# A change to a kernel

A Trainium2 kernel in raw Bass. Each change is traced through the code before it is run; then its result is given, and at the end why.

## The inputs

From the reference program:

~~~python
D_MODEL = 1024
BATCH = 1
SEQ = 2048
DEPTH = 1
N_META = 16
MLA_HEADS = 4
QK_NOPE_DIM = 128
QK_ROPE_DIM = 64
QK_HEAD_DIM = QK_NOPE_DIM + QK_ROPE_DIM
V_HEAD_DIM = 128
Q_LORA_RANK = 256
KV_LORA_RANK = 256
ROPE_THETA = 10000.0
Q_BLOCK = 128
DN_HEADS = 4
DN_HEAD_DIM = 128
DN_WIDTH = DN_HEADS * DN_HEAD_DIM
DN_CONV_WIDTH = 4
DN_CHUNK = 64
MIX_WIDTH = MLA_HEADS * V_HEAD_DIM + DN_WIDTH
IN_COLS = Q_LORA_RANK + KV_LORA_RANK + QK_ROPE_DIM + 3 * DN_WIDTH + DN_WIDTH + 2 * DN_HEADS
D_FF = 2816
FFN_CONV_WIDTH = 3
NORM_EPS = 1e-6
kernel_name = "hymba_mla_gdn_convglu_layer"
_drawn_inputs = setup_inputs
def setup_inputs(seed: int = 0) -> dict:
    key = jax.random.key(seed)
    ks = jax.random.split(key, 26)
    f32 = jnp.float32
    nrm = lambda k, shape, scale: jax.random.normal(k, shape, f32) * scale
    gain = lambda k, shape: 1.0 + 0.02 * jax.random.normal(k, shape, f32)
    Ld = DEPTH
    dt = jnp.exp(jax.random.uniform(ks[14], (Ld, DN_HEADS), f32, math.log(1e-3), math.log(1e-1)))
    return {
        "x": nrm(ks[0], (BATCH, SEQ, D_MODEL), 1.0),
        "meta_tokens": nrm(ks[1], (N_META, D_MODEL), 1.0),
        "attn_norm_w": gain(ks[2], (Ld, D_MODEL)),
        "w_in": nrm(ks[3], (Ld, D_MODEL, IN_COLS), D_MODEL ** -0.5),
        "q_a_norm_w": gain(ks[4], (Ld, Q_LORA_RANK)),
        "w_q_b": nrm(ks[5], (Ld, Q_LORA_RANK, MLA_HEADS * QK_HEAD_DIM), Q_LORA_RANK ** -0.5),
        "kv_a_norm_w": gain(ks[6], (Ld, KV_LORA_RANK)),
        "w_kv_b": nrm(ks[7], (Ld, KV_LORA_RANK, MLA_HEADS * (QK_NOPE_DIM + V_HEAD_DIM)), KV_LORA_RANK ** -0.5),
        "q_norm_w": gain(ks[8], (Ld, QK_HEAD_DIM)),
        "k_norm_w": gain(ks[9], (Ld, QK_HEAD_DIM)),
        "mla_out_norm_w": gain(ks[10], (Ld, V_HEAD_DIM)),
        "dn_conv_w": nrm(ks[11], (Ld, DN_CONV_WIDTH, 3 * DN_WIDTH), DN_CONV_WIDTH ** -0.5),
        "dn_A_log": jnp.log(jax.random.uniform(ks[12], (Ld, DN_HEADS), f32, 1.0, 16.0)),
        "dn_dt_bias": dt + jnp.log(-jnp.expm1(-dt)),
        "dn_out_norm_w": gain(ks[13], (Ld, DN_HEAD_DIM)),
        "w_out": nrm(ks[15], (Ld, MIX_WIDTH, D_MODEL), MIX_WIDTH ** -0.5),
        "ffn_norm_w": gain(ks[16], (Ld, D_MODEL)),
        "w_gate": nrm(ks[17], (Ld, D_MODEL, D_FF), D_MODEL ** -0.5),
        "w_up": nrm(ks[18], (Ld, D_MODEL, D_FF), D_MODEL ** -0.5),
        "ffn_conv_w": nrm(ks[19], (Ld, FFN_CONV_WIDTH, D_FF), FFN_CONV_WIDTH ** -0.5),
        "ffn_conv_b": nrm(ks[20], (Ld, D_FF), 0.01),
        "w_down": nrm(ks[21], (Ld, D_FF, D_MODEL), D_FF ** -0.5),
    }
def setup_inputs(seed=0):
    import zlib
    import numpy as np
    out = dict(_drawn_inputs(seed))
    spreads = {}
    factors = {'q_a_norm_w': 4.972,
     'kv_a_norm_w': 2.909,
     'q_norm_w': 4.541,
     'k_norm_w': 4.69,
     'mla_out_norm_w': 11.256,
     'dn_out_norm_w': 21.721,
     'ffn_norm_w': 4.694,
     'ffn_conv_b': 27.318}
    for name, (base, spread) in spreads.items():
        noise = np.random.default_rng([zlib.crc32(name.encode()), seed]).standard_normal(out[name].shape)
        drawn = base * np.exp(spread * noise) if base else spread * noise
        out[name] = __import__('jax').numpy.asarray(drawn.astype(out[name].dtype))
    for name, factor in factors.items():
        out[name] = (out[name] * factor).astype(out[name].dtype)
    return out
~~~

## The kernel

This version passes the check below. Parts that the changes do not touch are left out, as marked.

~~~python
from contextlib import ExitStack
import numpy as np
import concourse.bass as bass
from concourse import mybir
F32 = mybir.dt.float32
F32R = mybir.dt.float32r
ALU = mybir.AluOpType
ACT = mybir.ActivationFunctionType
AX = mybir.AxisListType
P = 128
SEQ = 2048
N_META = 16
L = N_META + SEQ
TILES = -(-L // P)
LP = TILES * P
D = 1024
KD = D // P
HEADS = 4
NOPE, ROPE, VD = 128, 64, 128
# ... lines 20 to 23 left out
CHUNK = 64
DN_PAD = (-N_META) % CHUNK
# ... lines 26 to 30 left out
TOKW = 2 * LORA + DNW + ROPE + 2 * HEADS
# ... lines 32 to 34 left out
def tiles(eng, n, front, mid, back=None):
    def at(t):
        return (t, t % 2, t // 2)
    def step(t, nxt, prev):
        if nxt is not None and front:
            front(*nxt)
        if mid:
            mid(*t)
        if prev is not None and back:
            back(*prev)
    if front:
        front(*at(0))
    step(at(0), at(1), None)
    turns = (n - 2) // 2
    with eng.Fori(0, turns) as p:
        even, odd, even2, odd2 = (2 * p, 0, p), (2 * p + 1, 1, p), (2 * p + 2, 0, p + 1), (2 * p + 3, 1, p + 1)
        step(odd, even2, even)
        step(even2, odd2, odd)
    for t in range(2 * turns + 1, n):
        step(at(t), at(t + 1) if t + 1 < n else None, at(t - 1))
    if back:
        back(*at(n - 1))
def steps(eng, n, *parts):
    first, last = min(o for o, _ in parts), max(o for o, _ in parts)
    start = 1 - first + (1 - first) % 2
    def single(t):
        for o, part in parts:
            if 0 <= t + o < n:
                part(t + o, (t + o) % 2, (t + o) // 2)
    for t in range(-last, start):
        single(t)
    turns = (n - 1 - last - start) // 2
    with eng.Fori(0, turns) as p:
        for i in range(2):
            for o, part in parts:
                t = start + i + o
                part(2 * p + t, t % 2, p + t // 2)
    for t in range(start + 2 * turns, n - first):
        single(t)
# ... lines 74 to 84 left out
def f(ap):
    return ap.bitcast(F32)
# ... lines 87 to 91 left out
def stage_project(nc, A, S):
    with ExitStack() as ctx:
        r = Room(nc, ctx, "pj")
        w_hi = r.sb("w_hi", [P, KD, TOKW], F32R)
        w_lo = r.sb("w_lo", [P, KD, TOKW], F32R)
        w_raw = [r.sb(f"w_raw{i}", [P, TOKW]) for i in range(2)]
# ... lines 98 to 102 left out
        u_hi = [r.sb(f"u_hi{i}", [P, KD, P], F32R) for i in range(2)]
        u_lo = [r.sb(f"u_lo{i}", [P, KD, P], F32R) for i in range(2)]
# ... lines 105 to 107 left out
        pT = r.ps("pT", [P, KD, P])
        pP = [r.ps(f"pP{i}", [P, 3, 512]) for i in range(2)]
        w_loaded, w_half, w_ready = r.sems("w_loaded"), r.sem("w_half"), r.sem("w_ready")
        consts, id_made, head_loaded = r.sem("consts"), r.sem("id_made"), r.sem("head_loaded")
        x_loaded, x_sum, x_root, x_inv = r.sems("x_loaded"), r.sems("x_sum"), r.sems("x_root"), r.sems("x_inv")
        xn_ready, turned, hi_ready, u_ready = r.sems("xn_ready"), r.sems("turned"), r.sems("hi_ready"), r.sem("u_ready")
        projected, tok_ready = r.sems("projected"), r.sems("tok_ready")
# ... lines 115 to 117 left out
        def _(sp):
            sp.dma_start(gain[:, :], A["attn_norm_w"][0:1, :].to_broadcast([P, D])).then_inc(consts, 16)
            def load(t, s, u):
                sp.wait_ge(xn_ready[s], u)
                if isinstance(t, int) and t == 0:
                    sp.dma_start(xt[0][0:N_META, :], A["meta_tokens"]).then_inc(head_loaded, 16)
                    sp.dma_start(xt[0][N_META:P, :], A["x"][0, 0:P - N_META, :]).then_inc(x_loaded[0], 16)
                elif isinstance(t, int) and t == TILES - 1:
                    sp.dma_start(xt[s][0:L % P, :], A["x"][0, SEQ - L % P:SEQ, :]).then_inc(x_loaded[s], 16)
                else:
                    sp.dma_start(xt[s][:, :], A["x"][0, bass.ds(t * P - N_META, P), :]).then_inc(x_loaded[s], 16)
            def weights():
                for k in range(KD):
                    if k >= 2:
                        sp.wait_ge(w_ready, k - 1)
                    rows = slice(k * P, k * P + P)
                    w = A["w_in"][0, rows, :]
                    for to, of, n in ((0, 0, 2 * LORA), (2 * LORA, C_Z, DNW), (2 * LORA + DNW, C_KPE, ROPE),
# ... lines 136 to 144 stand in the diff
        def _(pool):
            make_identity(pool, ident, id_made)
            def store(t, s, u):
                cols = bass.ds(t * P, P)
                pool.wait_ge(u_ready, t + 1)
                pool.dma_start(S["uT"][0, :, :, cols], f(u_hi[s][:, :, :])).then_inc(u_stored[s], 16)
                pool.dma_start(S["uT"][1, :, :, cols], f(u_lo[s][:, :, :])).then_inc(u_stored[s], 16)
                pool.wait_ge(tok_ready[s], u + 1)
                pool.dma_start(S["tok"][cols, :], tok[s][:, :]).then_inc(tok_stored[s], 16)
            tiles(pool, TILES, None, store)
            for s in range(2):
                pool.wait_ge(u_stored[s], 32 * ((TILES + 1 - s) // 2))
                pool.wait_ge(tok_stored[s], 16 * ((TILES + 1 - s) // 2))
        @block.scalar
        def _(act):
            def split(k):
                act.wait_ge(w_loaded[k % 2], 64 * (k // 2 + 1))
                act.activation(w_hi[:, k, :], w_raw[k % 2][:, :], ACT.Copy).then_inc(w_half, 1)
            def front(t, s, u):
                if isinstance(t, int) and t == 0:
                    act.wait_ge(head_loaded, 16)
                    act.wait_ge(consts, 17)
                act.wait_ge(x_loaded[s], 16 * (u + 1))
                act.activation(junk[:, :], xt[s][:, :], ACT.Square, accum_out=ss[s][:, 0:1]).then_inc(x_sum[s], 1)
# ... lines 169 to 181 stand in the diff
                act.activation(tok[s][:, 0:1024].rearrange("p (b n) -> p b n", b=2), pP[s][:, 0:2, :], ACT.Copy)
                act.activation(tok[s][:, 1024:TOKW], pP[s][:, 2, 0:TOKW - 1024], ACT.Copy).then_inc(tok_ready[s], 1)
            tiles(act, TILES, front, mid, back)
        @block.vector
        def _(dve):
            dve.memset(eps[:, :], EPS).then_inc(consts, 1)
            dve.wait_ge(consts, 17)
            def front(t, s, u):
                dve.wait_ge(x_root[s], u + 1)
                dve.reciprocal(ss[s][:, 2:3], ss[s][:, 1:2]).then_inc(x_inv[s], 1)
                dve.wait_ge(x_inv[s], u + 1)
# ... lines 193 to 207 stand in the diff
            pe.wait_ge(id_made, 2)
            def turn(t, s, u):
                pe.wait_ge(xn_ready[s], u + 1)
                pe.wait_ge(u_ready, t)
                for k in range(KD):
                    m = pe.transpose(pT[:, k, :], xn[s][:, k * P:k * P + P], ident[:, :])
                m.then_inc(turned[s], 1)
            def multiply(t, s, u):
                pe.wait_ge(u_ready, t + 1)
                pe.wait_ge(tok_ready[s], u)
                for k in range(KD):
                    if isinstance(t, int) and t == 0:
                        pe.wait_ge(w_ready, k + 1)
                    for n_pass, (a, b) in enumerate(((u_hi, w_hi), (u_hi, w_lo), (u_lo, w_hi))):
                        for bank, lo, n in ((0, 0, 512), (1, 512, 512), (2, 1024, TOKW - 1024)):
# ... lines 223 to 229 stand in the diff
        QW, KVW = HEADS * QK, HEADS * (NOPE + VD)
        w_raw = r.sb("w_raw", [P, 2, QW + KVW])
        w_hi = r.sb("w_hi", [P, 2, QW + KVW], F32R)
        w_lo = r.sb("w_lo", [P, 2, QW + KVW], F32R)
        ident = r.sb("ident", [P, P])
        eps = r.sb("eps", [P, 1])
# ... lines 236 to 266 left out
        consts, id_made, w_loaded = r.sem("consts"), r.sem("id_made"), r.sem("w_loaded")
        w_half, w_ready = r.sem("w_half"), r.sem("w_ready")
# ... lines 269 to 271 left out
        multiplied, q_out, kv_out = r.sems("multiplied"), r.sems("q_out"), r.sems("kv_out")
        squares, sums, sums_all, roots, inverses = r.sems("squares"), r.sems("sums"), r.sems("sums_all"), r.sems("roots"), r.sems("inverses")
        scaled, pool_step, q_rotated, k_turned, k_rotated = r.sems("scaled"), r.sem("pool_step"), r.sems("q_rotated"), r.sems("k_turned"), r.sems("k_rotated")
        turned, qx_ready, kx_ready, stored, v_stored = r.sems("turned"), r.sems("qx_ready"), r.sems("kx_ready"), r.sems("stored"), r.sems("v_stored")
        block = ctx.enter_context(nc.Block())
        @block.sync
        def _(sp):
            sp.dma_start(w_raw[:, :, 0:QW], A["w_q_b"][0].rearrange("(k p) n -> p k n", p=P)).then_inc(w_loaded, 16)
            sp.dma_start(w_raw[:, :, QW:], A["w_kv_b"][0].rearrange("(k p) n -> p k n", p=P)).then_inc(w_loaded, 16)
# ... lines 281 to 286 left out
            def load(t, s, u):
                rows = bass.ds(t * P, P)
                sp.wait_ge(latn_ready[s], u)
                sp.wait_ge(w_loaded, 32)
                sp.dma_start(lat[s][:, :], S["tok"][rows, 0:2 * LORA]).then_inc(loaded[s], 16)
                sp.dma_start(kpe[s][:, :], S["tok"][rows, 2 * LORA + DNW:2 * LORA + DNW + ROPE]).then_inc(loaded[s], 16)
            def load_tables(t, s, u):
                sp.wait_ge(k_rotated[s], u)
                sp.wait_ge(w_loaded, 32)
                sp.dma_start(trig[s][:, :, :], A["rope"][bass.ds(t * P, P), :, :]).then_inc(trig_loaded[s], 16)
            def store(t, s, u):
# ... lines 298 to 300 left out
                sp.wait_ge(w_loaded, 32)
                for x, to in ((qx, S["qT"]), (kx, S["kT"])):
                    sp.dma_start(to[:, 0:NOPE, cols].rearrange("h d t -> d h t"), x[s][:, 0:4, :]).then_inc(stored[s], 16)
                    for odd in range(2):
                        rows = slice(odd * ROPE, odd * ROPE + ROPE)
                        heads = to.rearrange("(g o) d t -> o g d t", o=2)[odd]
                        sp.dma_start(heads[:, NOPE:QK, cols].rearrange("g d t -> d g t"),
                                     x[s][rows, 4:6, :]).then_inc(stored[s], 16)
                sp.dma_start(S["v"][:, :, bass.ds(t, 1), :].rearrange("h p j d -> p (h j) d"), kv[s][:, :, NOPE:]).then_inc(v_stored[s], 16)
            steps(sp, TILES, (2, load), (1, load_tables), (-1, store))
            for s in range(2):
                sp.wait_ge(stored[s], 96 * ((TILES + 1 - s) // 2))
                sp.wait_ge(v_stored[s], 16 * ((TILES + 1 - s) // 2))
        @block.gpsimd
        def _(pool):
# ... lines 316 to 318 left out
            def rotate(t, s, u):
# ... lines 320 to 336 left out
                pool.tensor_tensor(kturn[:, 0:HALF], kprod[:, 0, :], kprod[:, 1, :], ALU.subtract)
                pool.tensor_tensor(kturn[:, HALF:], kprod[:, 2, :], kprod[:, 3, :], ALU.add).then_inc(k_turned[s], 1)
                pool.wait_ge(turned[s], u)
                pool.tensor_tensor(qrope[s][:, :, 0:HALF], qprod[:, 0, :, :], qprod[:, 1, :, :], ALU.subtract)
# ... lines 341 to 346 left out
            tiles(pool, TILES, None, rotate)
        @block.scalar
        def _(act):
            act.wait_ge(w_loaded, 32)
            act.activation(w_hi[:, :, :], w_raw[:, :, :], ACT.Copy).then_inc(w_half, 1)
# ... lines 352 to 363 left out
            def latents_hi(t, s, u):
                act.wait_ge(lat_turned[s], u + 1)
                act.wait_ge(multiplied[s], u)
                act.activation(l_hi[s][:, :, :], pL[:, :, :], ACT.Copy).then_inc(l_hi_ready[s], 1)
            def heads(t, s, u):
                act.wait_ge(multiplied[s], u + 1)
                act.wait_ge(scaled[s], u)
                act.wait_ge(v_stored[s], 16 * u)
                act.activation(q[s][:, :, :].rearrange("p h d -> p (h d)"), pQ[:, 0:QW], ACT.Copy).then_inc(q_out[s], 1)
                act.activation(kv[s][:, :, :].rearrange("p h d -> p (h d)"), pKV[:, :], ACT.Copy).then_inc(kv_out[s], 1)
# ... lines 374 to 382 left out
            def out(t, s, u):
                act.wait_ge(turned[s], u + 1)
                act.wait_ge(stored[s], 96 * u)
                act.activation(qx[s][:, 0:4, :], pX[:, 0, :, :], ACT.Copy, scale=nope_gain[:, 0:1])
                act.activation(qx[s][:, 4:6, :], pX[:, 2, 0:2, :], ACT.Copy).then_inc(qx_ready[s], 1)
            steps(act, TILES, (1, latents), (0, heads), (1, latents_hi), (0, head_roots), (-1, out))
        @block.vector
        def _(dve):
            dve.memset(eps[:, :], EPS).then_inc(consts, 1)
            dve.wait_ge(w_half, 1)
            dve.tensor_tensor(w_lo[:, :, :], w_raw[:, :, :], f(w_hi[:, :, :]), ALU.subtract).then_inc(w_ready, 1)
# ... lines 394 to 405 left out
            def latents_lo(t, s, u):
                dve.wait_ge(l_hi_ready[s], u + 1)
                dve.tensor_tensor(l_lo[s][:, :, :], pL[:, :, :], f(l_hi[s][:, :, :]), ALU.subtract).then_inc(l_ready[s], 1)
# ... lines 409 to 415 left out
            def scale(t, s, u):
# ... lines 417 to 419 left out
                dve.wait_ge(turned[s], u)
# ... lines 421 to 430 left out
            steps(dve, TILES, (1, latents), (0, heads), (1, latents_lo), (0, scale), (-1, out))
        @block.tensor
        def _(pe):
# ... lines 434 to 440 left out
            def heads(t, s, u):
                if isinstance(t, int) and t == 0:
                    pe.wait_ge(w_ready, 1)
                pe.wait_ge(l_ready[s], u + 1)
                pe.wait_ge(kv_out[1 - s], u + s)
                for to, w0, n, k0 in ((pQ[:, 0:512], 0, 512, 0), (pQ[:, 512:QW], 512, QW - 512, 0),
                                      (pKV[:, 0:512], QW, 512, 2), (pKV[:, 512:1024], QW + 512, 512, 2)):
                    for k in range(2):
                        for n_pass, (a, b) in enumerate(((l_hi, w_hi), (l_hi, w_lo), (l_lo, w_hi))):
                            m = pe.matmul(to, a[s][:, k0 + k, :], b[:, k, w0:w0 + n],
                                          start=(k == 0 and n_pass == 0), stop=(k == 1 and n_pass == 2))
                m.then_inc(multiplied[s], 1)
            def out(t, s, u):
# ... lines 454 to 463 left out
                m.then_inc(turned[s], 1)
            steps(pe, TILES, (0, heads), (1, latents), (-1, out))
def stage_conv(nc, A, S):
    with ExitStack() as ctx:
# ... lines 468 to 473 left out
        REST = YW - FULL * P
        u_hi = r.sb("u_hi", [P, KD, L], F32R)
        u_lo = r.sb("u_lo", [P, KD, L], F32R)
        w_raw = [r.sb(f"w_raw{i}", [P, KD, P]) for i in range(2)]
        w_hi = [r.sb(f"w_hi{i}", [P, KD, P], F32R) for i in range(2)]
        w_lo = [r.sb(f"w_lo{i}", [P, KD, P], F32R) for i in range(2)]
# ... lines 480 to 486 left out
        pT = [r.ps(f"pT{i}", [P, 4, P]) for i in range(2)]
        consts, id_made, taps_turned, zeroed = r.sem("consts"), r.sem("id_made"), r.sem("taps_turned"), r.sem("zeroed")
        taps_ready, u_loaded = r.sem("taps_ready"), r.sems("u_loaded", NG)
        w_loaded, w_half, w_ready = r.sems("w_loaded"), r.sems("w_half"), r.sems("w_ready")
        product, raw_out, conv_step = r.sems("product"), r.sems("raw_out", NG), r.sem("conv_step")
        convolved, active, turned = r.sems("convolved"), r.sems("active"), r.sems("turned")
# ... lines 493 to 497 left out
        def _(sp):
            sp.dma_start(taps_in[:, :], A["dn_conv_w"][0].rearrange("j (m p) -> (j m) p", p=P)).then_inc(consts, 16)
            def load(t, s, u):
                sp.wait_ge(w_ready[s], u)
                sp.wait_ge(consts, 16)
                sp.dma_start(w_raw[s][:, :, :], A["w_in"][0].rearrange("(k p) n -> p k n", p=P)[
                    :, :, bass.ds(C_QKV + t * P, P)]).then_inc(w_loaded[s], 16)
                if isinstance(t, int) and t == 0:
                    for g in range(NG):
                        part = slice(g * CG * N, (g + 1) * CG * N)
                        for k in range(KD):
                            sp.dma_start(f(u_hi[:, k, part]), S["uT"][0, :, k, part]).then_inc(u_loaded[g], 16)
                            sp.dma_start(f(u_lo[:, k, part]), S["uT"][1, :, k, part]).then_inc(u_loaded[g], 16)
# ... lines 511 to 525 left out
        def _(act):
            def split(t, s, u):
                act.wait_ge(w_loaded[s], 16 * (u + 1))
                act.wait_ge(product[s], NG * u)
                act.activation(w_hi[s][:, :, :], w_raw[s][:, :, :], ACT.Copy).then_inc(w_half[s], 1)
            def out(t, s, u):
                for g in range(NG):
# ... lines 533 to 535 left out
                    act.activation(raw[:, o:o + CG * N].rearrange("p (c n) -> p c n", c=CG),
                                   pG[g][:, :, 0:N], ACT.Copy).then_inc(raw_out[g], 1)
# ... lines 538 to 540 left out
            def copy(t, s, u):
                act.wait_ge(stored, 32 * t)
                for q, blocks in QUADS[0::2]:
                    act.wait_ge(turned[s], len(QUADS) * u + q + 1)
                    if q == len(QUADS) - 1:
                        act.wait_ge(out_dve, DVE_QUADS * (t + 1))
                    act.activation(ob[:, int(blocks[0]):int(blocks[-1]) + 1, :], pT[q % 2][:, 0:len(blocks), :],
                                   ACT.Copy).then_inc(out_act, 1)
            steps(act, MT, (1, split), (-1, silu), (0, out), (-1, copy))
        @block.vector
        def _(dve):
            dve.wait_ge(taps_turned, 1)
            dve.tensor_copy(taps[:, :], pT[0][:, 0, 0:TAPS * MT]).then_inc(taps_ready, 1)
            dve.wait_ge(taps_ready, 1)
            dve.wait_ge(zeroed, 3)
            def split(t, s, u):
                dve.wait_ge(w_half[s], u + 1)
                dve.tensor_tensor(w_lo[s][:, :, :], w_raw[s][:, :, :], f(w_hi[s][:, :, :]), ALU.subtract).then_inc(w_ready[s], 1)
            def convolve(t, s, u):
                for g in range(NG):
                    dve.wait_ge(raw_out[g], t + 1)
                dve.wait_ge(turned[s], len(QUADS) * u)
# ... lines 563 to 572 left out
            def out(t, s, u):
                dve.wait_ge(stored, 32 * t)
                for q, blocks in QUADS[1::2]:
                    dve.wait_ge(turned[s], len(QUADS) * u + q + 1)
                    dve.tensor_copy(ob[:, int(blocks[0]):int(blocks[-1]) + 1, :], pT[q % 2][:, 0:len(blocks), :]).then_inc(out_dve, 1)
            steps(dve, MT, (1, split), (-1, out), (0, convolve))
        @block.tensor
        def _(pe):
            pe.wait_ge(id_made, 2)
            pe.wait_ge(consts, 16)
            pe.transpose(pT[0][:, 0, 0:TAPS * MT], taps_in[:, :], ident[0:TAPS * MT, 0:TAPS * MT]).then_inc(taps_turned, 1)
            def multiply(t, s, u):
                pe.wait_ge(w_ready[s], u + 1)
# ... lines 586 to 596 left out
            def turn(t, s, u):
# ... lines 598 to 600 left out
                for q, blocks in QUADS:
# ... lines 602 to 608 left out
                    m.then_inc(turned[s], 1)
# ... lines 610 to 618 left out
HALVES = (slice(0, C2), slice(C2, P))
def stage_gates(nc, A, S):
    with ExitStack() as ctx:
# ... lines 622 to 653 left out
        sums, turned, stored = r.sem("sums"), r.sem("turned"), r.sem("stored")
        block = ctx.enter_context(nc.Block())
        @block.sync
        def _(sp):
            assert DN_PAD + N_META == CHUNK
            sp.wait_ge(cleared, 1)
            rows = S["tok"][:, TOKW - 2 * HEADS:TOKW]
# ... lines 661 to 725 left out
        def _(dve):
# ... lines 727 to 742 left out
            for hh in range(2):
                rows = HALVES[hh]
# ... lines 745 to 769 left out
def stage_intra(nc, A, S):
    with ExitStack() as ctx:
# ... lines 772 to 795 left out
        pT = [r.ps(f"pT{i}", [P, 2, 2, P]) for i in range(2)]
# ... lines 797 to 804 left out
        kd_ready, turned, kq_ready, qg_ready = (r.sems(x) for x in ("kd_ready", "turned", "kq_ready", "qg_ready"))
        kk, n_ready, nq_ready, n_turned, nt_out = (r.sems(x) for x in ("kk", "n_ready", "nq_ready", "n_turned", "nt_out"))
        x_ready, final_mm, w_out, u_out, all_out, stored = (
# ... lines 808 to 812 left out
        def _(sp):
            sp.dma_start(sc[:, :, :, :], S["sc"]).then_inc(consts, 16)
            def load(t, s, u):
                sp.wait_ge(qg_ready[s], u)
                sp.wait_ge(kd_ready[s], u)
                sp.wait_ge(consts, 16)
                rows = S["dtok"][bass.ds(t * P, P), :].rearrange("(c t) (e h d) -> h t c e d", c=2, h=2, d=P)
                for hh in range(2):
                    for c in range(2):
                        sp.dma_start(qkv[s][HALVES[hh], c, :, :], rows[hh, :, c]).then_inc(loaded[s], 16)
                sp.dma_start(grow[s][:, :, :].rearrange("p u n -> p (u n)"),
                             S["gcr"][bass.ds(t * UNITS, UNITS), :].rearrange("u n -> (u n)")
                             .unsqueeze(0).to_broadcast([P, UNITS * P])).then_inc(loaded[s], 16)
# ... lines 826 to 1019 left out
        def _(pe):
            pe.wait_ge(masks, 1)
            def turn(c):
# ... lines 1023 to 1081 left out
def stage_scan(nc, A, S):
    with ExitStack() as ctx:
# ... lines 1084 to 1097 left out
        def _(sp):
            sp.dma_start(egl[:, :, :, :], S["egl"]).then_inc(consts, 16)
            def load(t, s, u):
                sp.wait_ge(o_done[s], u)
                sp.wait_ge(consts, 16)
                sp.dma_start(prod[s][:, :, :, :], S["prod"][bass.ds(t, 1)].rearrange("a p g k n -> (a p) g k n")
                             ).then_inc(loaded[s], 16)
            def store(t, s, u):
                sp.wait_ge(o_out[s], u + 1)
                sp.wait_ge(consts, 16)
                rows = S["o_dn"][bass.ds(t * CHUNK, CHUNK), :].rearrange("t (g h d) -> h t g d", h=2, d=P)
                for hh in range(2):
                    sp.dma_start(rows[hh], osb[s][HALVES[hh], :, :]).then_inc(stored[s], 16)
# ... lines 1111 to 1123 left out
        def _(dve):
# ... lines 1125 to 1127 left out
            def scan(t, s, u):
                dve.wait_ge(o_done[1 - s], u + s)
                for gg in range(2):
                    dve.wait_ge(ws[gg], t + 1)
                    dve.tensor_tensor(vn[:, gg, :], prod[s][:, gg, U_, :], pW[gg][:, 0:P], ALU.subtract).then_inc(v_ready[gg], 1)
# ... lines 1133 to 1165 left out
def stage_attention(nc, A, S):
    with ExitStack() as ctx:
# ... lines 1168 to 1203 left out
        pT = [r.ps(f"pT{i}", [P, 4, P]) for i in range(2)]
# ... lines 1205 to 1259 left out
        def _(act):
            act.wait_ge(id_made, 2)
            def piece(n, slot, j, free):
                if j == 0:
                    act.wait_ge(k_loaded, 16 * (n + 1))
                    act.wait_ge(pv_done, free)
                    act.activation(k_hi[slot][:, :], k_raw[:, :], ACT.Copy).then_inc(kv_half, 1)
                elif j == 1:
                    act.wait_ge(kr_loaded, 32 * (n + 1))
                    act.activation(kr[slot][:, :], kr_raw[:, :], ACT.Copy).then_inc(kv_half, 1)
                else:
                    act.wait_ge(v_loaded, 16 * (n + 1))
                    act.activation(v[slot][:, :, 0, :], v_raw[:, :, :], ACT.Copy).then_inc(kv_half, 1)
            def group(p, gi):
# ... lines 1274 to 1277 left out
                act.activation(qr_hi[s][:, 0:n], qr_raw[s][:, 0:n], ACT.Copy).then_inc(q_half, 1)
# ... lines 1279 to 1291 left out
            def hi(p, b):
                for g in range(CH[b]):
                    m = BEFORE[b] + g
                    n = min(4, BLOCKS[b][1] + 1 - 4 * g)
                    act.wait_ge(t_done, CT * p + m + 1)
                    act.wait_ge(pv_done, CT * p + max(m - 1, 0))
                    act.activation(pt_hi[m % 2][:, 0:n, :], pT[m % 2][:, 0:n, :], ACT.Copy).then_inc(hi_done, 1)
                    if g == 0:
                        if b:
                            o2(p, b - 1)
                        if b + 1 < NB:
                            exp(p, b + 1)
            for j in range(3):
                piece(0, 0, j, 0)
            with act.Fori(0, TURNS) as p:
                group(p, 0)
                exp(p, 0)
                for b in range(NB):
                    if b in PIECE_AT:
                        slot, j = PIECE_AT[b]
                        piece(2 * p + 2 - slot, slot, j, CT * p + (0 if slot else BEFORE[TILES]))
                    if b in GROUP_AT:
                        group(p, GROUP_AT[b])
                    hi(p, b)
                o2(p, NB - 1)
        @block.vector
        def _(dve):
            dve.wait_ge(mask_made, 2)
            def piece(n, slot, j):
                dve.wait_ge(kv_half, 3 * n + j + 1)
                if j == 0:
                    o = dve.tensor_tensor(k_lo[slot][:, :], k_raw[:, :], f(k_hi[slot][:, :]), ALU.subtract)
                elif j == 1:
                    low = HALVES[1]
                    o = dve.tensor_tensor(kr[slot][low, :], kr_raw[low, :], f(kr[slot][low, :]), ALU.subtract)
                else:
                    o = dve.tensor_tensor(v[slot][:, :, 1, :], v_raw[:, :, :], f(v[slot][:, :, 0, :]), ALU.subtract)
                o.then_inc(kv_split, 1)
            def group(p, gi):
                s, n = gi % 2, min(4, TILES - 4 * (gi % QG)) * P
                dve.wait_ge(q_half, GT * p + gi + 1)
                dve.tensor_tensor(q_lo[s][:, 0:n], q_raw[s][:, 0:n], f(q_hi[s][:, 0:n]), ALU.subtract)
                dve.tensor_tensor(qr_lo[s][:, 0:n], qr_raw[s][0:ROPE, 0:n], f(qr_hi[s][0:ROPE, 0:n]),
                                  ALU.subtract).then_inc(q_ready, 1)
# ... lines 1336 to 1364 left out
            def lo(p, b, chunks):
                for g in chunks:
# ... lines 1367 to 1369 left out
                    dve.tensor_tensor(pt_lo[m % 2][:, 0:n, :], pT[m % 2][:, 0:n, :], f(pt_hi[m % 2][:, 0:n, :]),
                                      ALU.subtract).then_inc(lo_done, 1)
# ... lines 1372 to 1402 left out
        def _(pe):
# ... lines 1404 to 1421 left out
            def turn(p, b, g):
# ... lines 1423 to 1426 left out
                for j in range(4 * g, min(4 * g + 4, i + 1)):
                    t = pe.transpose(pT[m % 2][:, j - 4 * g, :], p_row[b % 2][:, j * P:j * P + P], ident[:, :])
# ... lines 1429 to 1442 left out
            with pe.Fori(0, TURNS) as p:
# ... lines 1444 to 1446 left out
                for b in range(NB):
                    ahead = CH[b + 2] if b + 2 < NB else 0
                    if b == 0:
                        turn(p, 0, 0)
                    for i in range(max(CH[b], ahead)):
                        if i < ahead:
                            scores(p, b + 2, i)
                        if i + 1 < CH[b]:
                            turn(p, b, i + 1)
                        elif i + 1 == CH[b] and b + 1 < NB:
                            turn(p, b + 1, 0)
                        if i < CH[b]:
                            values(p, b, i)
def stage_out(nc, A, S):
    with ExitStack() as ctx:
        r = Room(nc, ctx, "ot")
        NH = 2 * HEADS
        REST = L - (TILES - 1) * P
        w_hi = r.sb("w_hi", [P, KD, D], F32R)
        w_lo = r.sb("w_lo", [P, KD, D], F32R)
        w_raw = [r.sb(f"w_raw{i}", [P, D]) for i in range(4)]
# ... lines 1468 to 1478 left out
        m_hi = [r.sb(f"m_hi{i}", [P, KD, P], F32R) for i in range(2)]
# ... lines 1480 to 1486 left out
        u_hi = [r.sb(f"u_hi{i}", [P, KD, P], F32R) for i in range(2)]
        u_lo = [r.sb(f"u_lo{i}", [P, KD, P], F32R) for i in range(2)]
        pT = r.ps("pT", [P, KD, P])
        pU = r.ps("pU", [P, KD, P])
        pP = [r.ps(f"pP{i}", [P, 2, 512]) for i in range(2)]
        w_loaded, w_half, w_ready = r.sems("w_loaded", 4), r.sem("w_half"), r.sem("w_ready")
# ... lines 1493 to 1496 left out
        turned, m_half, m_ready = r.sems("turned"), r.sems("m_half"), r.sems("m_ready")
        multiplied, h2_ready, h2_sum, h2_log, h2_root = (
            r.sems(x) for x in ("multiplied", "h2_ready", "h2_sum", "h2_log", "h2_root"))
        xn_ready, xn_turned, u_half, u_ready = (r.sems(x) for x in ("xn_ready", "xn_turned", "u_half", "u_ready"))
# ... lines 1501 to 1503 left out
        def _(sp):
# ... lines 1505 to 1508 left out
            def load(t, s, u):
                rows = slice(0, P)
                mla, dn = bass.ds(t * P, P), bass.ds(t * P + DN_PAD, P)
                if isinstance(t, int) and t == TILES - 1:
                    rows, mla, dn = slice(0, REST), slice(t * P, L), slice(t * P + DN_PAD, L + DN_PAD)
                sp.wait_ge(mixed[s], u)
                sp.wait_ge(id_made, 2)
# ... lines 1516 to 1522 stand in the diff
                        sp.dma_start(w_raw[k % 4][:, :], A["w_out"][0, k * P:k * P + P, :]).then_inc(w_loaded[k % 4], 16)
            steps(sp, TILES, (2, load))
        @block.gpsimd
        def _(pool):
            make_identity(pool, ident, id_made)
            pool.dma_start(res[0][0:N_META, :], A["meta_tokens"]).then_inc(head_loaded, 16)
            pool.dma_start(res[0][N_META:P, :], A["x"][0, 0:P - N_META, :]).then_inc(res_loaded[0], 16)
            pool.dma_start(res[1][:, :], A["x"][0, P - N_META:2 * P - N_META, :]).then_inc(res_loaded[1], 16)
            pool.wait_ge(consts, 16 * (NH + 1))
            def gate(t, s, u):
                pool.wait_ge(z_inv[s], u + 1)
# ... lines 1534 to 1543 left out
            def residual(t, s, u):
                if isinstance(t, int) and t + 2 >= TILES:
                    return
                pool.wait_ge(h2_ready[s], u + 1)
                if isinstance(t, int) and t + 2 == TILES - 1:
# ... lines 1549 to 1551 left out
            def store(t, s, u):
                cols = bass.ds(t * P, P)
                pool.wait_ge(u_ready[s], u + 1)
                pool.dma_start(S["u2T"][0, :, :, cols], f(u_hi[s][:, :, :])).then_inc(u_stored[s], 16)
                pool.dma_start(S["u2T"][1, :, :, cols], f(u_lo[s][:, :, :])).then_inc(u_stored[s], 16)
            steps(pool, TILES, (2, gate), (-2, store), (-1, residual))
            for s in range(2):
                pool.wait_ge(u_stored[s], 32 * ((TILES + 1 - s) // 2))
        @block.scalar
        def _(act):
            act.preload_act_table_set("natural_log_exp_and_others")
            act.wait_ge(eps_set, 1)
            def norm(t, s, u):
                act.wait_ge(y_loaded[s], 32 * (u + 1))
                act.wait_ge(summed[s], u)
                act.activation(sq[s][:, :, :], y[s][:, :, :], ACT.Square).then_inc(squared[s], 1)
                act.wait_ge(z_loaded[s], 16 * (u + 1))
                act.wait_ge(yg_ready[s], u)
                act.activation(ez[s][:, :], z[s][:, :], ACT.Exp, scale=-1.0).then_inc(z_exp[s], 1)
                act.wait_ge(summed[s], u + 1)
                act.activation(st[s][:, 1, :], st[s][:, 0, :], ACT.Ln, bias=eps[:, :], scale=1.0 / P).then_inc(logs[s], 1)
# ... lines 1573 to 1586 stand in the diff
                act.activation(u_hi[s][:, :, :], pU[:, :, :], ACT.Copy).then_inc(u_half[s], 1)
            def norm2(t, s, u):
                act.wait_ge(h2_ready[s], u + 1)
                act.dma_start(S["h2"][bass.ds(t * P, P), :], h2[s][:, :]).then_inc(h2_stored[s], 16)
                act.activation(junk[:, :], h2[s][:, :], ACT.Square, accum_out=st2[s][:, 0:1]).then_inc(h2_sum[s], 1)
                act.wait_ge(h2_sum[s], u + 1)
# ... lines 1593 to 1595 left out
            steps(act, TILES, (2, norm), (0, hi), (-1, norm2), (-2, u_part))
            for s in range(2):
                act.wait_ge(h2_stored[s], 16 * ((TILES + 1 - s) // 2))
        @block.vector
        def _(dve):
            dve.memset(eps[:, :], EPS).then_inc(eps_set, 1)
            dve.wait_ge(consts, 16 * (NH + 1))
            def norm(t, s, u):
                dve.wait_ge(squared[s], u + 1)
                dve.wait_ge(logs[s], u)
                dve.tensor_reduce(st[s][:, 0, :], sq[s][:, :, :], AX.X, ALU.add).then_inc(summed[s], 1)
                dve.wait_ge(z_exp[s], u + 1)
# ... lines 1608 to 1617 stand in the diff
                dve.wait_ge(turned[s], u)
                dve.tensor_tensor(mix[s][:, :].rearrange("p (h d) -> p h d", d=P), yg[s][:, :, :],
                                  st[s][:, 2, :].unsqueeze(2).to_broadcast([P, NH, P]), ALU.mult).then_inc(mixed[s], 1)
# ... lines 1621 to 1626 stand in the diff
            def norm2(t, s, u):
                dve.wait_ge(multiplied[s], u + 1)
                if isinstance(t, int) and t == 0:
                    dve.wait_ge(head_loaded, 16)
                dve.wait_ge(res_loaded[s], 16 * (u + 1))
                dve.wait_ge(h2_stored[s], 16 * u)
# ... lines 1633 to 1639 left out
            steps(dve, TILES, (1, scale), (2, norm), (0, lo), (-1, norm2), (-2, u_part), (-1, normed))
        @block.tensor
        def _(pe):
            pe.wait_ge(id_made, 2)
            def turn(t, s, u):
                pe.wait_ge(mixed[s], u + 1)
                pe.wait_ge(m_ready[1 - s], u + s)
                for k in range(KD):
                    m = pe.transpose(pT[:, k, :], mix[s][:, k * P:k * P + P], ident[:, :])
                m.then_inc(turned[s], 1)
            def turn2(t, s, u):
                pe.wait_ge(xn_ready[s], u + 1)
                pe.wait_ge(u_ready[1 - s], u + s)
# ... lines 1653 to 1655 left out
            def multiply(t, s, u):
                pe.wait_ge(m_ready[s], u + 1)
                pe.wait_ge(h2_ready[s], u)
                for k in range(KD):
                    if isinstance(t, int) and t == 0:
                        pe.wait_ge(w_ready, k + 1)
                    for n_pass, (a, b) in enumerate(((m_hi, w_hi), (m_hi, w_lo), (m_lo, w_hi))):
# ... lines 1663 to 1665 left out
                m.then_inc(multiplied[s], 1)
            steps(pe, TILES, (0, turn), (-1, multiply), (-2, turn2))
def stage_ffn(nc, A, S):
    with ExitStack() as ctx:
        r = Room(nc, ctx, "ff")
        B = 512
# ... lines 1672 to 1679 left out
        u_hi = r.sb("u_hi", [P, KD, B], F32R)
        u_lo = r.sb("u_lo", [P, KD, B], F32R)
        g_hi = r.sb("g_hi", [P, FT, B], F32R)
        g_lo = r.sb("g_lo", [P, FT, B], F32R)
        w_raw = [r.sb(f"w_raw{i}", [P, 2 * KD * P]) for i in range(2)]
        w_hi = [r.sb(f"w_hi{i}", [P, 2 * KD * P], F32R) for i in range(2)]
        w_lo = [r.sb(f"w_lo{i}", [P, 2 * KD * P], F32R) for i in range(2)]
# ... lines 1687 to 1702 left out
        w_loaded, w_half, w_ready, unit_done = (r.sems(x) for x in ("w_loaded", "w_half", "w_ready", "unit_done"))
# ... lines 1704 to 1708 left out
        def block_steps(eng, b, split, mid, back, down):
            w0, c0 = b * USES, b * (FT // 2)
            pairs = (FT - 2) // 2
            def step(t, s, u, prev):
                if split:
                    split(*((t + 1, 1 - s, w0 + u + s)))
                if mid:
                    mid(t, s, c0 + u)
                if prev is not None and back:
                    back(*prev)
            if split:
                split(0, 0, w0)
# ... lines 1721 to 1727 left out
            for j in range(DOWN):
                if split and j + 1 < DOWN:
                    n = FT + j + 1
                    split(n, n % 2, w0 + n // 2)
# ... lines 1732 to 1739 left out
        def _(sp):
# ... lines 1741 to 1744 left out
            def load(n, s, u):
                sp.wait_ge(unit_done[s], u)
                sp.wait_ge(consts, 64)
                if isinstance(n, int) and n >= FT:
                    j = n - FT
                    cols = slice(j // HS * 512, j // HS * 512 + 512)
                    for i in range(2):
                        ft = 2 * (j % HS) + i
                        sp.dma_start(w_raw[s][:, i * 512:i * 512 + 512],
                                     A["w_down"][0, ft * P:ft * P + P, cols]).then_inc(w_loaded[s], 16)
                else:
                    for i, name in enumerate(("w_gate", "w_up")):
                        sp.dma_start(w_raw[s][:, i * D:i * D + D].rearrange("p (k n) -> p k n", n=P),
                                     A[name][0].rearrange("(k p) n -> p k n", p=P)[:, :, bass.ds(n * P, P)]
                                     ).then_inc(w_loaded[s], 16)
            all_blocks(sp, lambda b: block_steps(sp, b, load, None, None, None))
        @block.gpsimd
        def _(pool):
            make_identity(pool, ident, id_made)
            for b in range(BLOCKS):
                cols = slice(N_META + b * B, N_META + b * B + B)
                if b == 0:
                    for k in range(KD):
                        pool.dma_start(f(u_hi[:, k, :]), S["u2T"][0, :, k, cols]).then_inc(u_loaded, 16)
                        pool.dma_start(f(u_lo[:, k, :]), S["u2T"][1, :, k, cols]).then_inc(u_loaded, 16)
                for half in range(2):
# ... lines 1771 to 1774 left out
                    if half == 0 and b + 1 < BLOCKS:
# ... lines 1776 to 1778 left out
                        for k in range(KD):
                            pool.dma_start(f(u_hi[:, k, :]), S["u2T"][0, :, k, nxt]).then_inc(u_loaded, 16)
                            pool.dma_start(f(u_lo[:, k, :]), S["u2T"][1, :, k, nxt]).then_inc(u_loaded, 16)
# ... lines 1782 to 1786 left out
        def _(act):
            act.wait_ge(id_made, 2)
            def split(n, s, u):
                w = D if isinstance(n, int) and n >= FT else 2 * D
                act.wait_ge(w_loaded[s], 32 * (u + 1))
                act.wait_ge(unit_done[s], u)
                act.activation(w_hi[s][:, 0:w], w_raw[s][:, 0:w], ACT.Copy).then_inc(w_half[s], 1)
            def run(b):
                def gate(t, s, c):
                    act.wait_ge(gate_done[s], c + 1)
                    act.wait_ge(convolved[s], c)
                    act.activation(gb[s][:, HALO:B], pG[s][:, 0:B - HALO], ACT.Copy)
                    before = pD[s][:, 0:HALO] if isinstance(b, int) else halo[:, bass.ds(t, 1), :].rearrange("p a n -> p (a n)")
                    act.activation(gb[s][:, 0:HALO], before, ACT.Copy).then_inc(halo_used[s], 1)
                    act.wait_ge(halo_used[s], c + 1)
                    act.activation(gb[s][:, B:], pG[s][:, B - HALO:], ACT.Copy)
                    act.activation(halo[:, bass.ds(t, 1), :].rearrange("p a n -> p (a n)"), pG[s][:, B - HALO:], ACT.Copy).then_inc(gate_out[s], 1)
                def silu(t, s, c):
# ... lines 1805 to 1807 left out
                    act.activation(g_hi[:, bass.ds(t, 1), :].rearrange("p a n -> p (a n)"), g[s][:, :],
                                   ACT.Copy).then_inc(g_half[s], 1)
                block_steps(act, b, split, gate, silu, None)
            all_blocks(act, run)
        @block.vector
        def _(dve):
# ... lines 1814 to 1818 left out
            def split(n, s, u):
                w = D if isinstance(n, int) and n >= FT else 2 * D
                dve.wait_ge(w_half[s], u + 1)
                dve.tensor_tensor(w_lo[s][:, 0:w], w_raw[s][:, 0:w], f(w_hi[s][:, 0:w]), ALU.subtract).then_inc(w_ready[s], 1)
            def run(b):
# ... lines 1824 to 1833 left out
                def glu(t, s, c):
# ... lines 1835 to 1840 left out
                    dve.tensor_tensor(g_lo[:, one, :].rearrange("p a n -> p (a n)"), g[s][:, :],
                                      f(g_hi[:, one, :].rearrange("p a n -> p (a n)")), ALU.subtract).then_inc(g_ready[s], 1)
# ... lines 1843 to 1852 left out
        def _(pe):
# ... lines 1854 to 1859 left out
            def run(b):
                w0 = b * USES
                def gate_up(t, s, c):
# ... lines 1863 to 1865 left out
                    pe.wait_ge(w_ready[s], u + 1)
# ... lines 1867 to 1878 left out
                def down(j):
                    s, half, first = j % 2, j // HS, 2 * (j % HS)
                    pe.wait_ge(w_ready[s], w0 + (FT + j) // 2 + 1)
# ... lines 1882 to 1897 left out
def build(nc, A, S, only=None):
# ... lines 1899 to 1918 left out
def declare(nc, arrays):
    A = {name: nc.dram_tensor(f"in_{name}", arrays[f"in_{name}"].shape, F32, kind="ExternalInput").ap()
         for name in _INS + ["rope"]}
    A["out"] = nc.dram_tensor("out", (1, SEQ, D), F32, kind="ExternalOutput").ap()
    S = {name: nc.dram_tensor(f"scr_{name}", shape, F32, kind="Internal").ap() for name, shape in SCRATCH.items()}
# ... lines 1924 to 1933 left out
~~~

## The check

Each version is built for the chip and then run in the instruction-level simulator with its race detector on. The run must end, and the outputs must be finite and agree with the reference within bounds. A version can fail by a data race, a semaphore race, a deadlock, NaN or inf, wrong values, a read of memory that it has not written, or a refusal by the build. The simulator fills memory that was never written with NaN and refuses most reads of bytes that still belong to an earlier tile.

## Change 1, to the kernel above

~~~diff
--- before.py
+++ after.py
@@ -136,9 +136,10 @@
                                       (2 * LORA + DNW + ROPE, C_AB, 2 * HEADS)):
                         sp.dma_start(w_raw[k % 2][:, to:to + n], w[:, of:of + n]).then_inc(w_loaded[k % 2], 16)
             load(0, 0, 0)
+            load(1, 1, 0)
             weights()
             def later(t, s, u):
-                if not (isinstance(t, int) and t == 0):
+                if not (isinstance(t, int) and t < 2):
                     load(t, s, u)
             tiles(sp, TILES, later, None)
         @block.gpsimd
@@ -169,13 +170,13 @@
                 act.wait_ge(x_sum[s], u + 1)
                 act.activation(ss[s][:, 1:2], ss[s][:, 0:1], ACT.Sqrt, bias=eps[:, :],
                                scale=1.0 / D).then_inc(x_root[s], 1)
-                if isinstance(t, int) and t == 0:
-                    for k in range(KD):
-                        split(k)
             def mid(t, s, u):
                 act.wait_ge(turned[s], u + 1)
                 act.wait_ge(u_stored[s], 32 * u)
                 act.activation(u_hi[s][:, :, :], pT[:, :, :], ACT.Copy).then_inc(hi_ready[s], 1)
+                if isinstance(t, int) and t == 0:
+                    for k in range(KD):
+                        split(k)
             def back(t, s, u):
                 act.wait_ge(projected[s], u + 1)
                 act.wait_ge(tok_stored[s], 16 * u)
@@ -193,15 +194,15 @@
                 dve.wait_ge(turned[s], u)
                 dve.scalar_tensor_tensor(out=xn[s][:, :], in0=xt[s][:, :], scalar=ss[s][:, 2:3], in1=gain[:, :],
                                          op0=ALU.mult, op1=ALU.mult).then_inc(xn_ready[s], 1)
+            def mid(t, s, u):
+                dve.wait_ge(hi_ready[s], u + 1)
+                dve.wait_ge(projected[s], u)
+                dve.tensor_tensor(u_lo[s][:, :, :], pT[:, :, :], f(u_hi[s][:, :, :]), ALU.subtract).then_inc(u_ready, 1)
                 if isinstance(t, int) and t == 0:
                     for k in range(KD):
                         dve.wait_ge(w_half, k + 1)
                         dve.tensor_tensor(w_lo[:, k, :], w_raw[k % 2][:, :], f(w_hi[:, k, :]),
                                           ALU.subtract).then_inc(w_ready, 1)
-            def mid(t, s, u):
-                dve.wait_ge(hi_ready[s], u + 1)
-                dve.wait_ge(projected[s], u)
-                dve.tensor_tensor(u_lo[s][:, :, :], pT[:, :, :], f(u_hi[s][:, :, :]), ALU.subtract).then_inc(u_ready, 1)
             tiles(dve, TILES, front, mid)
         @block.tensor
         def _(pe):
@@ -223,7 +224,7 @@
                             m = pe.matmul(pP[s][:, bank, 0:n], a[s][:, k, :], b[:, k, lo:lo + n],
                                           start=(k == 0 and n_pass == 0), stop=(k == KD - 1 and n_pass == 2))
                 m.then_inc(projected[s], 1)
-            tiles(pe, TILES, None, turn, multiply)
+            steps(pe, TILES, (0, turn), (-1, multiply))
 def stage_qkv(nc, A, S):
     with ExitStack() as ctx:
         r = Room(nc, ctx, "qkv")
@@ -1516,7 +1517,7 @@
                 sp.dma_start(y[s][rows, 0:HEADS, :], S["o_mla"][mla, :].rearrange("t (h d) -> t h d", d=P)).then_inc(y_loaded[s], 16)
                 sp.dma_start(y[s][rows, HEADS:, :], S["o_dn"][dn, :].rearrange("t (h d) -> t h d", d=P)).then_inc(y_loaded[s], 16)
                 sp.dma_start(z[s][rows, :], S["tok"][mla, 2 * LORA:2 * LORA + DNW]).then_inc(z_loaded[s], 16)
-                if isinstance(t, int) and t == 0:
+                if isinstance(t, int) and t == 2:
                     for k in range(KD):
                         if k >= 4:
                             sp.wait_ge(w_ready, k - 3)
@@ -1573,14 +1574,14 @@
                 act.wait_ge(mixed[s], u)
                 act.wait_ge(logs[s], u + 1)
                 act.activation(st[s][:, 2, :], st[s][:, 1, :], ACT.Exp, scale=-0.5).then_inc(rooted[s], 1)
+            def hi(t, s, u):
+                act.wait_ge(turned[s], u + 1)
+                act.wait_ge(multiplied[s], u)
+                act.activation(m_hi[s][:, :, :], pT[:, :, :], ACT.Copy).then_inc(m_half[s], 1)
                 if isinstance(t, int) and t == 0:
                     for k in range(KD):
                         act.wait_ge(w_loaded[k % 4], 16 * (k // 4 + 1))
                         act.activation(w_hi[:, k, :], w_raw[k % 4][:, :], ACT.Copy).then_inc(w_half, 1)
-            def hi(t, s, u):
-                act.wait_ge(turned[s], u + 1)
-                act.wait_ge(multiplied[s], u)
-                act.activation(m_hi[s][:, :, :], pT[:, :, :], ACT.Copy).then_inc(m_half[s], 1)
             def u_part(t, s, u):
                 act.wait_ge(xn_turned[s], u + 1)
                 act.wait_ge(u_stored[s], 32 * u)
@@ -1608,10 +1609,6 @@
                 dve.tensor_scalar(ez[s][:, :], ez[s][:, :], 3e38, 1.0, ALU.min, ALU.add).then_inc(z_one, 1)
                 dve.wait_ge(z_one, t + 1)
                 dve.reciprocal(ez[s][:, :], ez[s][:, :]).then_inc(z_inv[s], 1)
-                if isinstance(t, int) and t == 0:
-                    for k in range(KD):
-                        dve.wait_ge(w_half, k + 1)
-                        dve.tensor_tensor(w_lo[:, k, :], w_raw[k % 4][:, :], f(w_hi[:, k, :]), ALU.subtract).then_inc(w_ready, 1)
             def scale(t, s, u):
                 dve.wait_ge(yg_ready[s], u + 1)
                 dve.wait_ge(rooted[s], u + 1)
@@ -1621,6 +1618,10 @@
             def lo(t, s, u):
                 dve.wait_ge(m_half[s], u + 1)
                 dve.tensor_tensor(m_lo[s][:, :, :], pT[:, :, :], f(m_hi[s][:, :, :]), ALU.subtract).then_inc(m_ready[s], 1)
+                if isinstance(t, int) and t == 0:
+                    for k in range(KD):
+                        dve.wait_ge(w_half, k + 1)
+                        dve.tensor_tensor(w_lo[:, k, :], w_raw[k % 4][:, :], f(w_hi[:, k, :]), ALU.subtract).then_inc(w_ready, 1)
             def u_part(t, s, u):
                 dve.wait_ge(u_half[s], u + 1)
                 dve.tensor_tensor(u_lo[s][:, :, :], pU[:, :, :], f(u_hi[s][:, :, :]), ALU.subtract).then_inc(u_ready[s], 1)
~~~

### Trace

1. Hunks in order.
   - Project sync: `load(1, 1, 0)` is issued before `weights()`, and `later` skips t < 2; touches xt[1], x_loaded[1].
   - Project scalar: the `split(k)` loop moves from `front` to `mid` at t == 0, after `hi_ready`; touches w_raw, w_hi, w_half.
   - Project vector: the w_lo loop moves from `front` to `mid`, after `u_ready`; touches w_lo, w_ready.
   - Project tensor: `tiles(pe, TILES, None, turn, multiply)` becomes `steps(pe, TILES, (0, turn), (-1, multiply))`.
   - Out sync: the w_out loads are guarded by `t == 2` instead of `t == 0`; touches w_raw[0..3], w_loaded[0..3].
   - Out scalar: the w_hi copies move from `norm` to `hi`.
   - Out vector: the w_lo loop moves from `norm` to `lo`.

2. Constants: L = 2064, so TILES = 17. `tiles` runs front 0, front 1, mid 0, then for t = 1..14 in 7 loop turns front t+1, mid t, back t-1, then t = 15 and 16 singly, then back 16.

3. Project sync. Is tile 1 loaded once, and tile 2 at all? `later` is called with plain 0 and 1 (both skipped), then with `2 * p + 2` and `2 * p + 3`, which are not ints, then 16. Tile 1 comes from the early call, whose `sp.wait_ge(xn_ready[s], u)` is a wait for 0. load(2) waits xn_ready[0] >= 1, after Square and the scaling have read xt[0]. Loads 0 to 16 each occur once.

4. Project start-up: does the moved split form a cycle? Scalar does front 0, front 1 (x_loaded[1] >= 16, issued before any weight wait), then mid 0. Vector does front 0, front 1 (x_root[1] >= 1 from scalar front 1), then mid 0. Tensor turn(0) needs only xn_ready[0] >= 1 and u_ready >= 0, and gives turned[0]. Scalar copies u_hi[0], then split(0) waits w_loaded[0] >= 64, four DMAs. Vector sets u_ready = 1, then follows w_half. Sync at k = 2 waits w_ready >= 1, which vector mid 0 gives. The chain advances to w_ready = 8.
   The old position had front 1 behind the weights, and load(1) now precedes them, so scalar front 1 does not wait on w_ready.

5. w_raw reuse in project: `sp.wait_ge(w_ready, k - 1)` precedes the DMA for k, and w_ready follows w_half, so both readers of k - 2 are done. The four increments per k - 2 have also landed before those for k start on the same semaphore. Ordered.

6. Tensor hunk: `steps` with offsets 0, -1 gives first = -1, last = 0, start = 2. Singles: turn 0; turn 1 with multiply 0. Loop turns = (17 - 1 - 0 - 2) // 2 = 7: turn 2p+2, multiply 2p+1, turn 2p+3, multiply 2p+2. Tail: turn 16 with multiply 15, then multiply 16. That is the order `tiles` gave with no front. Slots: t = 2 gives s = 0, u = p+1. multiply(0) keeps int 0, so its `w_ready` waits are still emitted. Nothing changes here.

7. Out sync: `steps(sp, TILES, (2, load))`. first = last = 2; start = 1 - 2 + (-1) % 2 = 0. Singles t = -2, -1 give load(0) and load(1) with ints. turns = (17 - 1 - 2 - 0) // 2 = 7; inside `eng.Fori`, `part(2 * p + t, t % 2, p + t // 2)` gives load(2p+2) and load(2p+3). The tail range(14, 15) gives load(16).
   Does any call pass the int 2? Tile 2 arrives only as `2 * p + 2`, with p the engine's loop variable. The body is written once for all trips, so p is no Python int; the same functions rely on this for `t == TILES - 1`. `isinstance(t, int) and t == 2` is false at every call: ints 0, 1, 16 only. No w_out DMA is emitted, and w_loaded never leaves 0.

8. Who waits on it? Scalar `steps` has last = 2, first = -2, start = 4: norm 0, norm 1, then at t = 0 norm 2 and hi 0. norm 2 needs load(2), which the loop issues after mixed[0] >= 1 from vector scale 0, so it runs. hi 0 gets turned[0] from turn(0), copies m_hi[0], then reaches `act.wait_ge(w_loaded[k % 4], 16 * (k // 4 + 1))` with k = 0: w_loaded[0] >= 16. Nothing increments it. Vector lo 0 then waits w_half >= 1, tensor multiply(0) waits w_ready >= 1, and norm2, the stores and later loads all stop behind them.

9. Moved blocks in out: hi 0 and lo 0 precede multiply(0) in dependence, and turn(1) needs m_ready[0] >= 1, set before the w_lo loop. No cycle of their own.

10. Ranking: the project stage closes everywhere. In the out stage the missing loads stall scalar on every schedule, before any matmul could read unwritten w_hi, since `pe.wait_ge(w_ready, k + 1)` guards it. The forecast is a hang in stage_out.

Verdict before the run: it deadlocks (chance of passing: 3 in 100).

### Result

The version deadlocked.

~~~text
DeadlockException: Deadlock detected!
simulate(): machine quiescent with 56 timeline(s) still parked — deadlock:
  core 0 I-10643: parked on SemWait { wait: SyncWait { sync_type: semaphore, id: 132, ant_name: Some("ot_mixed0"), wait_mode: sem_ge_reg, wait_value: None, wait_reg: Some("SP_tmp_10640") }, receive_overhead_ns: 0 }
  core 0 I-10740: parked on SemWait { wait: SyncWait { sync_type: semaphore, id: 128, ant_name: Some("ot_z_inv1"), wait_mode: sem_ge_imm, wait_value: Some(2), wait_reg: None }, receive_overhead_ns: 8 }
  core 0 I-10946: parked on SemWait { wait: SyncWait { sync_type: semaphore, id: 100, ant_name: Some("ot_w_loaded0"), wait_mode: sem_ge_imm, wait_value: Some(16), wait_reg: None }, receive_overhead_ns: 8 }
  core 0 I-11218: parked on SemWait { wait: SyncWait { sync_type: semaphore, id: 104, ant_name: Some("ot_w_half"), wait_mode: sem_ge_imm, wait_value: Some(1), wait_reg: None }, receive_overhead_ns: 7 }
[cut]
~~~

## Trying a fix

Steps 7 and 8: scalar's `ot_w_loaded0` wait for 16 and vector's `ot_w_half` wait for 1 follow from the never-true `t == 2`; the message is cut afterwards. The weight loads behind the refill waits (k >= 4) must here follow load(2): at `t == 1`, norm 2 would wait behind them, while their refill waits need hi 0.

~~~diff
--- before.py
+++ after.py
@@ -1518,10 +1518,11 @@
                 sp.dma_start(y[s][rows, HEADS:, :], S["o_dn"][dn, :].rearrange("t (h d) -> t h d", d=P)).then_inc(y_loaded[s], 16)
                 sp.dma_start(z[s][rows, :], S["tok"][mla, 2 * LORA:2 * LORA + DNW]).then_inc(z_loaded[s], 16)
-                if isinstance(t, int) and t == 2:
+            def weights(t, s, u):
+                if isinstance(t, int) and t == 0:
                     for k in range(KD):
                         if k >= 4:
                             sp.wait_ge(w_ready, k - 3)
                         sp.dma_start(w_raw[k % 4][:, :], A["w_out"][0, k * P:k * P + P, :]).then_inc(w_loaded[k % 4], 16)
-            steps(sp, TILES, (2, load))
+            steps(sp, TILES, (2, load), (0, weights))
         @block.gpsimd
         def _(pool):
~~~

Offsets 2 and 0 give start = 2: loads 0 to 3 are singles, `weights(0)` follows load(2), six turns load 4 to 15, and the tail loads 16. Norm 2, hi 0 and lo 0 need nothing from load(3), so `w_ready` can release the refills. The new risk is an unseen dependence on tile 3 or a later fault that the hang hid; the printed order makes both unlikely. Chance of passing: 91 in 100.

The patched version passed the check.

The patch cures the fault: the run ends with outputs within bounds, and `weights` is reached with a plain 0 after load(2). The run does not test each moved hunk alone, and the patched version was not run on a chip. Nothing of the change is undone. load(3) stands behind all eight weight loads and the four `w_ready` waits among them, as it would have if the guard on tile 2 had held.

## Why change 1 failed

Of the calls that `steps` makes here, a test on `isinstance(t, int)` holds only for those outside `eng.Fori`; that comes from the code of `steps`. Before the change the guard was `t == 0`, which the plain call load(0) met.

A chip would hang too: the instruction that increments the semaphore does not exist. The Trainium skill's page on hangs lists unsatisfiable semaphore waits as a cause.

The trace in hindsight. The forecast of a hang in the out stage was right. Step 7 decided it by listing the calls that `steps` makes, and step 8 followed the missing increment; both hold.

Step 6 is false in part. The order of the tensor calls is unchanged, but "keeps int 0", "still emitted" and "Nothing changes here" are wrong. Under `tiles` the first `multiply` was `back(*even)` inside `eng.Fori`, with `2 * p` for t, so its `w_ready` waits were not emitted. The old code was covered because vector's w_lo loop in `front` came before `u_ready`. The change to `steps` makes `multiply(0)` a call with a plain int and emits those waits, which are now needed because the w_lo loop follows `u_ready`. This does not touch the verdict.

The project-stage edits of steps 3 to 6 also stand in the patched version, which agrees with their closing there. Step 8's "Nothing increments it" takes it that the left-out lines of `stage_out` issue no other increment of `w_loaded`; the message, with the wait on `ot_w_loaded0` for 16 still parked, bears that out. The order argued for the patch also takes it that the left-out lines of `gate` need nothing from load(3), and the passing run agrees.

To carry over. When a one-time block is moved to another trip of a partly unrolled loop, list which trips are emitted with a Python int, since a guard on `isinstance(t, int)` silently emits nothing for a trip whose index is no Python int. Then check that the block's own waits do not stand ahead of a load that their producers need.
